# A change to a kernel

A Trainium2 kernel in Tile. Each change is traced through the code before it is run; then its result is given, and at the end why.

## The inputs

From the reference program:

~~~python
D_MODEL = 1024
BATCH = 1
SEQ = 1024
DEPTH = 1
CHUNK = 64
N_META = 16
EPS = 1e-6
POOL_GROUPS = 4
POOL_WINDOWS = (2, 4, 8, 16)
POOL_WIDTH = D_MODEL // 4
POOL_GDIM = POOL_WIDTH // POOL_GROUPS
CONV_WIDTH = D_MODEL // 4
CONV_KSIZE = 31
FOX_HEADS = 8
FOX_HEAD_DIM = 64
FOX_WIDTH = FOX_HEADS * FOX_HEAD_DIM
Q_BLOCK = 128
N_BRANCH = 3
IN_SPLITS = (POOL_WIDTH, CONV_WIDTH, CONV_WIDTH, FOX_WIDTH, FOX_WIDTH, FOX_WIDTH, FOX_HEADS, N_BRANCH * D_MODEL)
N_IN = sum(IN_SPLITS)
N_GROUPS = 4
EXPERTS_PER_GROUP = 4
N_EXPERTS = N_GROUPS * EXPERTS_PER_GROUP
TOP_K = 2
EXPERT_HIDDEN = D_MODEL // 4
MAX_STREAM_OFFSET = 4096
D_RNN = D_MODEL
LRU_BLOCK_W = 256
LRU_BLOCKS = D_RNN // LRU_BLOCK_W
CONV_W = 4
LRU_C = 8.0
MLA_HEADS = 16
V_HEAD = D_MODEL // MLA_HEADS
QK_NOPE = 64
QK_ROPE = 32
QK_HEAD = QK_NOPE + QK_ROPE
Q_LORA = 768
KV_LORA = 256
ROPE_THETA = 10000.0
N_BRANCH_2 = 2
IN_SPLITS_2 = (D_RNN, D_RNN, Q_LORA, KV_LORA, QK_ROPE, N_BRANCH_2 * D_MODEL)
def setup_inputs(seed=0):
    out = dict(first_inputs(seed))
    for name, value in second_inputs(seed + 1).items():
        if name != "x":
            out[name + "_2"] = value
    return out
def setup_inputs(seed=0):
    import zlib
    import numpy as np
    out = dict(_drawn_inputs(seed))
    spreads = {}
    factors = {'router_g_b': 3.791,
     'router_e_b': 6.258,
     'lru_ba_2': 54.642,
     'lru_bx_2': 33.655,
     'q_a_g_2': 4.033,
     'kv_a_g_2': 3.708,
     'q_norm_g_2': 4.871,
     'k_norm_g_2': 4.809,
     'router_group_b_2': 17.303,
     'router_expert_b_2': 13.926}
    for name, (base, spread) in spreads.items():
        noise = np.random.default_rng([zlib.crc32(name.encode()), seed]).standard_normal(out[name].shape)
        drawn = base * np.exp(spread * noise) if base else spread * noise
        out[name] = __import__('jax').numpy.asarray(drawn.astype(out[name].dtype))
    for name, factor in factors.items():
        out[name] = (out[name] * factor).astype(out[name].dtype)
    return out
~~~

## The kernel

This version passes the check below. Parts that the changes do not touch are left out, as marked.

~~~python
from contextlib import ExitStack
import numpy as np
import concourse.bass as bass
import concourse.tile as tile
from concourse import mybir
from concourse._compat import with_exitstack
F32 = mybir.dt.float32
F32R = mybir.dt.float32r
BF = mybir.dt.bfloat16
I32 = mybir.dt.int32
AF = mybir.ActivationFunctionType
OP = mybir.AluOpType
AX = mybir.AxisListType
PSUM = bass.MemoryType.PSUM
DRAM = bass.MemoryType.DRAM
T = 1024
D = 1024
# ... lines 18 to 36 left out
    def add(self, tag, gen, after=-1):
# ... lines 38 to 90 left out
class Kern:
    def __init__(self, ctx, tc, A, out, dbg=None):
        self.ctx, self.tc, self.A, self.out, self.dbg_out = ctx, tc, A, out, dbg or {}
        nc = self.nc = tc.nc
        self.te, self.ve, self.ac, self.gp, self.sy = nc.tensor, nc.vector, nc.scalar, nc.gpsimd, nc.sync
        ent = ctx.enter_context
        self.cst = ent(tc.tile_pool(name="cst", bufs=1))
        self.slab = ent(tc.tile_pool(name="slab", bufs=1))
# ... lines 99 to 108 left out
    def h(self, dt=F32):
        return self.slab.tile([128, 512], dt, name="s2", tag="s2", bufs=8)
    def p(self):
        return self.psp.tile([128, 512], F32, name="ps", tag="ps", bufs=8)
    def c(self, shape, dt=F32, name=None):
        self.nsm += 1
        return self.cst.tile(shape, dt, name=name or f"c{self.nsm}")
# ... lines 116 to 159 left out
        self.te.matmul(out, lhsT, rhs, start=start, stop=stop)
    def consts(self):
        ve, gp, A = self.ve, self.gp, self.A
# ... lines 163 to 167 left out
        self.idn = self.c([128, 128])
        ve.tensor_scalar(self.idn, jp[:, :128], 0.0, None, op0=OP.is_equal)
        self.idb = self.c([128, 128], BF)
        ve.tensor_copy(self.idb, self.idn)
# ... lines 172 to 181 left out
        gp.iota(self.io, pattern=[[1, 192]], base=0, channel_multiplier=0, allow_small_or_imprecise_dtypes=True)
        self.pcol = self.c([128, 1])
        gp.iota(self.pcol, pattern=[[1, 1]], base=0, channel_multiplier=1, allow_small_or_imprecise_dtypes=True)
        self.tid = self.c([128, 16])
        gp.iota(self.tid, pattern=[[0, 2], [1, 8]], base=0, channel_multiplier=0,
                allow_small_or_imprecise_dtypes=True)
# ... lines 188 to 190 left out
        self.sel = []
        for half in range(2):
# ... lines 193 to 199 left out
            self.sel.append(s)
# ... lines 201 to 220 left out
        ve = self.ve
# ... lines 222 to 233 left out
    def to_T(self, xs, half, g):
        for k in range(8):
            ps = self.p()
            for i in range(4):
                self.te.transpose(ps[:, i * 128:(i + 1) * 128], xs[i][:, k * 128:(k + 1) * 128], self.idn)
# ... lines 239 to 260 left out
        ps, o = self.p(), self.uo + 512 * half
# ... lines 262 to 266 left out
    def attn_max(self, H, half):
# ... lines 268 to 294 left out
        self.ve.tensor_reduce(m, mx, axis=AX.X, op=OP.max)
        yield HOLD if not off else -1
        ps = self.p()
        self.te.transpose(ps[:4, :128], m, self.idn)
# ... lines 299 to 301 left out
        row = qA[r:r + 1, half * 512:half * 512 + 512].rearrange("o (b q) -> o b q", b=4)
# ... lines 303 to 368 left out
    def pair_stream(self, units, side, lag):
        pend, later, blk = [], [], 0
        def pv(it):
# ... lines 372 to 375 left out
            for hh, H in enumerate(Hs):
                self.te.matmul(o[64 * hh:64 * hh + 64, c:], H["v"](j)[:rows], pf[:rows, hh, c:],
                               start=first, stop=last and not c, skip_group_check=True)
            if last and c:
                for hh in range(2):
                    self.te.matmul(o[64 * hh:64 * hh + 64, :], self.zb[:, 0:1].to_broadcast([128, 64]),
                                   self.zb[:, 0:1].to_broadcast([128, 512]), start=False, stop=True,
                                   skip_group_check=True)
# ... lines 384 to 443 left out
    def attn_sums(self, accs, rl):
        ps = self.p()
        for half in range(2):
            for hh in range(2):
                r = 32 * (2 * hh + half)
                self.te.matmul(ps[r:r + 32, :], self.ones32, accs[half][:, hh, :], start=True, stop=True,
                               skip_group_check=True)
# ... lines 451 to 458 left out
    def attn_norm(self, y, rr, out):
        for half in range(2):
            ps = self.p()
            self.te.matmul(ps, self.sel[half], rr, start=True, stop=True)
# ... lines 463 to 501 left out
    def u_one(self):
        A, te, ac, ve = self.A, self.te, self.ac, self.ve
# ... lines 504 to 523 left out
        for i in range(0, 4, 2):
# ... lines 525 to 528 left out
            for j in range(2):
# ... lines 530 to 532 left out
                for k in range(8):
                    te.transpose(P[k][:, o:o + 128], xt[:, k * 128:(k + 1) * 128], self.idn)
# ... lines 535 to 556 left out
        def rest():
# ... lines 558 to 568 left out
            for k in range(8):
                te.transpose(ps[:, k * NM:(k + 1) * NM], mt[:NM, k * 128:(k + 1) * 128], self.idn[:NM, :NM])
# ... lines 571 to 576 left out
            for k in range(8):
                ps = self.p()
                for i in range(4):
                    te.transpose(ps[:, i * 128:(i + 1) * 128], xs[4 + i][:, k * 128:(k + 1) * 128], self.idn)
# ... lines 581 to 587 left out
        A, ve, ac = self.A, self.ve, self.ac
# ... lines 589 to 619 left out
    def forget(self):
        fg, ve, ac = self.fgt, self.ve, self.ac
# ... lines 622 to 627 left out
        ve.tensor_tensor(w, w, x, op=OP.min)
        ac.activation(w, w, AF.Exp)
        self.log1p(w, u, l, z)
        ve.tensor_scalar(z, x, 0.0, None, op0=OP.min)
# ... lines 632 to 635 left out
        for b in range(9):
            rows = 128 if b < 8 else NM
            ps = self.p()
            self.te.transpose(ps[:8, :rows], lfv[:rows, b, :], self.idn[:rows, :rows])
# ... lines 640 to 642 left out
        on = self.t()
# ... lines 644 to 651 left out
        ve = self.ve
        ve.tensor_scalar(u, w, 1.0, None, op0=OP.add)
        self.ac.activation(l, u, AF.Ln)
        ve.tensor_scalar(u, u, -1.0, None, op0=OP.add)
        ve.tensor_scalar(z, u, 0.0, None, op0=OP.is_equal)
# ... lines 657 to 663 left out
        ac = self.ac
# ... lines 665 to 704 left out
        ac, ve = self.ac, self.ve
# ... lines 706 to 859 left out
        A, ac, ve = self.A, self.ac, self.ve
# ... lines 861 to 893 left out
        A, ac, ve, cw = self.A, self.ac, self.ve, self.cw
# ... lines 895 to 943 left out
        A, ac, ve = self.A, self.ac, self.ve
# ... lines 945 to 983 left out
        ac, ve = self.ac, self.ve
# ... lines 985 to 996 left out
                    ve.tensor_mul(m[:, sl], g[:, sl], ps)
                else:
                    ve.tensor_mul(g[:, sl], g[:, sl], ps)
                    ve.tensor_add(m[:, sl], m[:, sl], g[:, sl])
        def gate():
            pa, pb = self.projT(self.w())
            g = self.t()
            ac.activation(g[:, 0:512], pa, AF.Sigmoid)
            ac.activation(g[:, 512:1024], pb, AF.Sigmoid)
            return g
        self.ms = self.d([8, 128, T], F32, "ms1")
        mc = self.d([8, 128, T], F32, "mc1")
        zero = self.make_ys()
        for m in range(8):
            next(zero, None)
            next(zero, None)
            g = gate()
            mt = self.t()
            branch(self.w(), 0, self.ych, 4, g, True, mt)
            self.gp.dma_start(mc[m], mt[:, :T])
        self.ych = None
        for _ in zero:
            pass
        for m in range(8):
            if m == 7:
                self.mix_ahead(range(6))
            ga, gb = gate(), gate()
            mt = self.t()
            self.gp.dma_start(mt[:, :T], mc[m])
            W = self.w()
            side2.ensure("pool")
            side.ensure("conv")
            self.hook = None
            branch(W, 0, self.ya, 2, ga, False, mt)
            branch(W, 256, self.yb, 2, gb, False, mt)
            self.gp.dma_start(self.ms[m], mt[:, :T])
        self.ya = self.yb = None
    def ytile(self, W, o, ys, nk):
        wh, wl = W
        pa, pb = self.p(), self.p()
        for k in range(nk):
            ks = slice(o + k * 128, o + k * 128 + 128)
            for w, j in ((wh, 0), (wh, 1), (wl, 0)):
                f, e = k == 0 and w is wh and j == 0, k == nk - 1 and w is wl
                self.mm(pa, w[:, ks], ys[k][j][:, 0:512], f, e)
                self.mm(pb, w[:, ks], ys[k][j][:, 512:1024], f, e)
            if self.hook:
                self.hook(1280)
        return pa, pb
    def mix_load(self, wr_g, wr_e, br_g, br_e, g_ffn, E):
        R = 4 + E
        rw = self.slab.tile([128, 8, 36], F32, name="rw", tag="rw", bufs=1)
        self.sy.dma_start(rw[:, :, 0:4], wr_g.rearrange("(k p) e -> p k e", p=128))
        self.sy.dma_start(rw[:, :, 4:R], wr_e.rearrange("(k p) e -> p k e", p=128))
        rb = self.slab.tile([128, 36], F32, name="rb", tag="rb", bufs=1)
        self.bcast(br_g, 4, rb[:, 0:4])
        self.bcast(br_e, E, rb[:, 4:R])
        self.mw = (rw, rb, self.col(g_ffn, 8))
    def mix_st(self, half, ks):
        for k in ks:
            if k % 2 == 0:
                self.st.append(self.t())
            self.sy.dma_start(self.st[k // 2][:, (k % 2) * 512:(k % 2) * 512 + 512],
                              self.ms[k][:, half * 512:half * 512 + 512])
    def mix_ahead(self, ks):
        self.st = []
        self.mix_st(0, ks)
        self.LD, self.LS = 3, 1
        self.w_ahead()
    def mix_out(self, resid, g_ffn, lay, tag):
        ac, ve, te = self.ac, self.ve, self.te
        E = lay.E
        R = 4 + E
        rw, rb, gc = self.mw
        self.mw = None
        L = self.slab.tile([128, 8, 36], F32, name="L", tag="L", bufs=1)
        vs = self.d([T, D], F32, "vs" + tag)
        self.hk = []
        def part(k, mg):
            st = self.st
# ... lines 1077 to 1082 stand in the diff
                vT = self.t()
                for q in range(2):
                    ps = self.p()
                    for k in range(4):
                        kk = 4 * q + k
                        te.transpose(ps[:, k * 128:(k + 1) * 128], h[:, kk * 128:(kk + 1) * 128], self.idn)
                    ac.activation(vT[:, q * 512:(q + 1) * 512], ps, AF.Copy)
                vs.append(vT)
            yield
            ps = self.p()
# ... lines 1093 to 1107 stand in the diff
            self.sy.dma_start(h[:, :D], resid[i * 128:i * 128 + 128, :])
            self.hk.append(h)
        def step(k, i, ps):
            o = (i % 4) * 128
            wh, wl = W[k]
            mh, ml = mg[k][:, o:o + 128], mg[k][:, 512 + o:640 + o]
            for j, (m_, w) in enumerate(((mh, wh), (mh, wl), (ml, wh))):
                f, e = k == 0 and j == 0, k == 7 and j == 2
                self.mm(ps[0], m_, w[:, 0:512], f, e)
                self.mm(ps[1], m_, w[:, 512:1024], f, e)
        G, tail = 3, self.tail
        self.tail = None
        mg, W, pend, nxt = [], [], [], []
        def prep(k):
            part(k, mg)
            W.append(self.w())
        self.mix_st(0, range(2 * len(self.st), 7))
        for i in range(G):
            row(i)
        P = [(self.p(), self.p()) for _ in range(G)]
        prep(0)
        prep(1)
        for k in range(8):
            if k == 5:
                self.mix_st(0, [7])
            if k < 6:
                prep(k + 2)
            for i in range(G):
                step(k, i, P[i])
            if k in (0, 3) and tail:
                tail.pop(0)()
        tail, self.st = None, []
        self.mix_st(1, range(8))
        gb = self.t()
        self.bcast(g_ffn, D, gb)
        ve.tensor_tensor(rw[:, :, :R], rw[:, :, :R], gc[:, :, None].to_broadcast([128, 8, R]), op=OP.mult)
        rest = []
        def evac(i, p0, p1):
            h = self.hk[i]
            rs = slice(i * 128, i * 128 + 128)
            ve.tensor_add(h[:, 0:512], h[:, 0:512], p0)
            ve.tensor_add(h[:, 512:1024], h[:, 512:1024], p1)
            v = self.t()
            if i == 7:
                self.gp.tensor_tensor(v[:, :D], h[:, :D], gb[:, :D], op=OP.mult)
                yield
            ss = self.s(1)
            self.sumsq(h[:, :D], ss)
            if i == 7:
                yield
            r = self.rstd(ss, D, 1)
            if i == 7:
                pend[0][2] = r
                yield
            if i == 7:
                v, hg = self.t(), v
                ac.activation(v[:, :D].rearrange("t (k p) -> t k p", k=8), hg[:, :D].rearrange("t (p k) -> t k p", k=8),
                              AF.Copy, scale=r)
            else:
                ve.scalar_tensor_tensor(v[:, :D].rearrange("t (k p) -> t k p", k=8),
                                        h[:, :D].rearrange("t (p k) -> t k p", k=8), r,
                                        gb[:, :D].rearrange("t (p k) -> t k p", k=8), op0=OP.mult, op1=OP.mult)
            self.gp.dma_start(vs[rs, :], v[:, :D])
            if i < 7:
                pend.append((i, h, r))
            yield
        row(G)
        next(evac(0, *P.pop(0)))
        for i in range(G, 8):
            n = (0, 2, 2, 2, 1)[i - G]
            todo, pend = router(pend[:n]) if n else None, pend[n:]
            if i < 7:
                row(i + 1)
            ps = self.p(), self.p()
            for k in range(8):
                step(k, i, ps)
                if n and k in ((1, 2, 3) if i == 7 else (1, 4, 6)):
                    next(todo, None)
                if i == 6 and k in (4, 7):
                    next(ch, None)
# ... lines 1188 to 1226 left out
        return vs, self.route(L, lay, R_, tag)
    def choose(self, L, lay, t0, t1, R):
        ac, ve, te = self.ac, self.ve, self.te
# ... lines 1230 to 1232 left out
        arena, at = self.t(), [0]
# ... lines 1234 to 1264 left out
        ve.scalar_tensor_tensor(es, ohs[0], NEG, es, op0=OP.mult, op1=OP.add)
# ... lines 1266 to 1272 left out
            ve.tensor_tensor(R["S"][:, t + 1, :], R["S"][:, t, :], R["Ab"][:, t, :], op=OP.add)
        if t1 == 8:
            ve.tensor_copy(R["S"][:, 9, :], R["S"][:, 8, :])
# ... lines 1276 to 1298 left out
        E, sm, ve, gp = lay.E, self.slab, self.ve, self.gp
        R = {}
# ... lines 1301 to 1313 left out
        gp.tensor_scalar(up, self.pcol, float(E), None, op0=OP.is_ge)
        gp.tensor_scalar(R["wc"], up, 127.0, 1.0, op0=OP.mult, op1=OP.add)
        gp.tensor_scalar(pm, up, float(-E), None, op0=OP.mult)
        gp.tensor_tensor(pm, pm, self.pcol, op=OP.add)
# ... lines 1318 to 1336 left out
        ve, te = self.ve, self.te
# ... lines 1338 to 1351 left out
        ve.tensor_scalar(cmp, kr, kc, None, op0=OP.is_gt)
        ve.tensor_reduce(pos, cmp, axis=AX.X, op=OP.add)
        ve.tensor_scalar(perm, self.io[:E2, :E], pos, R["wc"][:E2], op0=OP.is_equal, op1=OP.mult)
        ps = self.p()
# ... lines 1356 to 1366 left out
    def route_rest(self, L, lay, R, tag, r, tr, ar, bt):
        ac, ve, te, gp = self.ac, self.ve, self.te, self.gp
# ... lines 1369 to 1385 left out
        ve.tensor_scalar(nov, nov, 0.0, 127.0, op0=OP.max, op1=OP.add)
# ... lines 1387 to 1391 left out
        ps = self.p()
# ... lines 1393 to 1399 left out
        ps = self.p()
        for j in range(4):
            te.matmul(ps[:, j * E:j * E + E], c4[:, j:j + 1].to_broadcast([E, 128]), self.idn[:E, :E],
                      start=True, stop=True)
        at = self.t()
        tab = at[:, :4 * E].rearrange("p (q e) -> p q e", e=E)
        ve.tensor_copy(at[:, :4 * E], ps[:, :4 * E])
        ps = None
# ... lines 1408 to 1424 left out
        ve.tensor_tensor(cap, rk, cap, op=OP.is_ge)
# ... lines 1426 to 1453 left out
        ps = self.p()
# ... lines 1455 to 1462 left out
        ps = None
# ... lines 1464 to 1469 left out
        ve.tensor_reduce(pg, dg, axis=AX.X, op=OP.add)
# ... lines 1471 to 1473 left out
        ve.tensor_scalar(q, d, 1.0, None, op0=OP.add)
# ... lines 1475 to 1482 left out
        ve.tensor_reduce(ei, cmp, axis=AX.X, op=OP.add)
# ... lines 1484 to 1486 left out
        ve.tensor_scalar(p4, self.pcol, 4.0, None, op0=OP.mult)
# ... lines 1488 to 1494 left out
        r.update(slot=slot, nr=nr, lix=lix, cw=cw, wi=wi)
# ... lines 1496 to 1516 left out
    def moe(self, r, vs, late=None):
        ac, ve, te, gp = self.ac, self.ve, self.te, self.gp
# ... lines 1519 to 1522 left out
        def gather(b):
            XG[b] = []
            for j, (s, n) in enumerate(lay.units(b)):
                x = self.t()
                gp.indirect_dma_start(out=x[:n, :D], out_offset=None, in_=vs,
                                      in_offset=bass.IndirectOffsetOnAxis(ap=r["idx"][:n, j, b:b + 1], axis=0))
                XG[b].append((x[:n], self.idn[:n, :n], s, n))
        def xT(b):
            X[b] = []
            for x, idn, s, n in XG.pop(b):
                if n <= small:
                    xx = self.t(F32R)[:, :16 * n].rearrange("p (k j n) -> p k j n", k=8, j=2)
                    ps = self.p()
                    for k in range(8):
                        te.transpose(ps[:, k * n:(k + 1) * n], x[:, k * 128:(k + 1) * 128], idn)
# ... lines 1538 to 1544 left out
                for q in range(0, 8, m):
                    ps, w = self.p(), min(m, 8 - q) * n
                    for k in range(q, min(q + m, 8)):
                        te.transpose(ps[:, (k - q) * n:(k - q + 1) * n], x[:, k * 128:(k + 1) * 128], idn)
# ... lines 1549 to 1582 left out
        def hT(b):
            HT[b] = []
            for h, s, n in Hn.pop(b):
                ps = self.p()
                for k in range(2):
                    te.transpose(ps[:, k * n:(k + 1) * n], h[:n, 256 + k * 128:256 + (k + 1) * 128], self.idn[:n, :n])
# ... lines 1589 to 1644 left out
    def moe_rest(self, r, vs, ys, w1, w3, w2):
        ac, ve, te, gp = self.ac, self.ve, self.te, self.gp
# ... lines 1647 to 1654 left out
        with self.tc.For_i(0, n, 1) as i:
# ... lines 1656 to 1659 left out
            gather(x[:, :D], vs, ix[:, 0:1])
            xh, xl = self.t(F32R), self.t(F32R)
            for q in range(2):
                ps = self.p()
                for k in range(4):
                    kk = 4 * q + k
                    te.transpose(ps[:, k * 128:(k + 1) * 128], x[:, kk * 128:(kk + 1) * 128], self.idn)
# ... lines 1667 to 1684 left out
            for k in range(2):
                te.transpose(ps[:, k * 128:(k + 1) * 128], h[:, 256 + k * 128:256 + (k + 1) * 128], self.idn)
# ... lines 1687 to 1755 left out
    def join(self, r, ys):
        A, ve, ac, te = self.A, self.ve, self.ac, self.te
# ... lines 1758 to 1832 left out
        def turn(p, L):
            o = 256 * p
            P = [self.p() for _ in range(4)]
            for c in range(2):
# ... lines 1837 to 1842 left out
                for k in range(8):
                    z = (k % 2) * 256 + c * 128
                    te.transpose(P[k // 2][:, z:z + 128], h[:, k * 128:(k + 1) * 128], self.idn)
# ... lines 1846 to 1905 left out
        A, ac, ve = self.A, self.ac, self.ve
# ... lines 1907 to 1912 left out
        ve.tensor_tensor(w, w, lam, op=OP.min)
# ... lines 1914 to 2030 left out
    def rotary(self):
        A, ac, ve, lt = self.A, self.ac, self.ve, self.lt
# ... lines 2033 to 2075 left out
        self.rt = [tab(b, gqn, o, lt[:, j * 128:(j + 1) * 128]) for j, (b, o) in enumerate(tabs4)]
        rk = [tab(b, gkn, o, rkt[:, j * 128:(j + 1) * 128]) for j, (b, o) in enumerate(tabs4)]
        return rk
    def latents(self):
        A, ac, ve = self.A, self.ac, self.ve
        gq = self.col(A["q_a_g_2"][0], 6)
        gv = self.col(A["kv_a_g_2"][0], 2)
        lt = self.lt = self.t()
# ... lines 2084 to 2108 left out
        kp = lt[:, 768:1024].rearrange("p (t c) -> p t c", t=8)
        sk = [self.s(4, tag="lk", bufs=2) for _ in range(2)]
        kt = [self.t(), self.t()]
        def fin(half):
# ... lines 2113 to 2117 left out
            for c in range(2):
# ... lines 2119 to 2121 left out
                for i in range(4):
                    self.te.transpose(ps[:, i * 128:i * 128 + 128],
                                      kt[half][:, i * 256 + c * 128:i * 256 + c * 128 + 128], self.idn)
# ... lines 2125 to 2129 left out
        for i in range(8):
# ... lines 2131 to 2142 left out
            if i == 3:
# ... lines 2144 to 2149 left out
                ss = self.s(8, tag="lt", bufs=2)
                ve.tensor_copy(ss, ps[:, :16].rearrange("p (t o) -> p t o", o=2)[:, :, 0])
                self.rq = lt[:, 1024:1032]
# ... lines 2153 to 2162 left out
        self.kr = lt[:, 512:768].rearrange("p (t c) -> p t c", t=8)
        self.rope(ve, kp[:, :, 0:16], kp[:, :, 16:32], rk, self.kr[:, :, 0:16], self.kr[:, :, 16:32], 8, 16)
        q = self.h()
        ve.tensor_mul(q[:, :256], lt[:, 768:1024], lt[:, 768:1024])
        self.kss = lt[:, 1040:1048]
# ... lines 2168 to 2186 left out
        ve.tensor_tensor(o1, v[0], v[1], op=OP.subtract)
        ve.tensor_tensor(o2, v[2], v[3], op=OP.add)
    def q_kv(self):
        ac, ve, gp = self.ac, self.ve, self.gp
# ... lines 2191 to 2194 left out
        pend, at = [], []
# ... lines 2196 to 2307 left out
        S = {}
# ... lines 2309 to 2351 left out
        self.kvc = self.lt = self.rt = self.kr = self.kss = self.rq = None
# ... lines 2353 to 2359 left out
    def prep_two(self, RW, SE, h, half, Hs):
        ac, ve = self.ac, self.ve
# ... lines 2362 to 2372 left out
        for src, a, b in ((raw[0], "kA", "kB"), (raw[1], "qA", "qB")):
            ps = self.p()
            for i in range(4):
                o = i * 192 + hh * 96
                self.te.transpose(ps[:96, i * 128:(i + 1) * 128], src[:, o:o + 96], self.idn)
# ... lines 2378 to 2391 left out
        ve, gp = self.ve, self.gp
# ... lines 2393 to 2419 left out
    def run(self):
# ... lines 2421 to 2440 left out
        vs, b1["r"] = self.mix_out(A["x"][0], A["norm2_g"][0], l1, "1")
# ... lines 2442 to 2444 left out
        ys = self.moe(b1["r"], vs, gains)
        self.moe_rest(b1["r"], vs, ys, A["exp_w1"][0], A["exp_w3"][0], A["exp_w2"][0])
# ... lines 2447 to 2456 left out
        vs, b2["r"] = self.mix_out(self.x2, A["norm_ffn_g_2"][0], l2, "2")
        self.LS, self.LD = MLS, MLD
        ys = self.moe(b2["r"], vs)
        self.moe_rest(b2["r"], vs, ys, A["w_gate_2"][0], A["w_up_2"][0], A["w_down_2"][0])
# ... lines 2461 to 2489 left out
~~~

## The check

Each version is built for the chip and then run in the instruction-level simulator with its race detector on. The run must end, and the outputs must be finite and agree with the reference within bounds. A version can fail by a data race, a semaphore race, a deadlock, NaN or inf, wrong values, a read of memory that it has not written, or a refusal by the build. The simulator fills memory that was never written with NaN and refuses most reads of bytes that still belong to an earlier tile. Tile gives a tile its slot at its first write; tiles of one tag take their slots in the order in which the code first writes them, while other ready work may be reordered; a deadlock over slots is found when the kernel is built. The race detector takes semaphore waits and drains, with what follows from them, as order. Queue order serves between TensorE's matmuls and transposes, except in the row-tile case below; on another engine it does not order a compute instruction's write after an earlier compute instruction's read, whatever the distance. It also counts as data races, when nothing orders them, two engines on one PSUM bank and 32-partition quadrant, reads included; two matmuls from different row tiles of one tiling mode into one bank and quadrant; and two Pool instructions in which different Q7 cores both read or both write the same 16 partitions, the cores being counted from each operand's start partition. A wait on an engine's compute instruction covers its earlier compute instructions. Most reads of SBUF or PSUM bytes last written under another tensor's name are refused, padding included.

## Change 1, to the kernel above

~~~diff
--- before.py
+++ after.py
@@ -1077,6 +1077,8 @@
             t = self.t(F32R)
             self.split(st[k // 2][:, (k % 2) * 512:(k % 2) * 512 + 512], t[:, 0:512], t[:, 512:1024])
             mg.append(t)
+        CW = 32 if R <= 32 else 64
+        NC = 128 // CW
         def router(todo):
             vs = []
             for i, h, r in todo:
@@ -1093,15 +1095,24 @@
             n = len(vs) * 128
             for j, vT in enumerate(vs):
                 for k in range(8):
-                    te.matmul(ps[:R, j * 128:j * 128 + 128], rw[:, k, :R], vT[:, k * 128:(k + 1) * 128],
-                              start=k == 0, stop=k == 7)
+                    o = k % NC * CW
+                    te.matmul(ps[o:o + R, j * 128:j * 128 + 128], rw[:, k, :R], vT[:, k * 128:(k + 1) * 128],
+                              start=k < NC, stop=k >= 8 - NC, skip_group_check=True)
             vs = vT = None
             lt = self.h()
-            ac.activation(lt[:R, :n], ps[:R, :n], AF.Copy)
+            for c in range(NC):
+                o = c * CW
+                if c % 2:
+                    ve.tensor_copy(lt[o:o + R, :n], ps[o:o + R, :n])
+                else:
+                    ac.activation(lt[o:o + R, :n], ps[o:o + R, :n], AF.Copy)
             yield
             ps = self.p()
             for j, (i, h, r) in enumerate(todo):
-                te.transpose(ps[:, j * 64:j * 64 + R], lt[:R, j * 128:j * 128 + 128], self.idn[:R, :R])
+                for c in range(NC):
+                    o = c * CW
+                    te.matmul(ps[:, j * 64:j * 64 + R], lt[o:o + R, j * 128:j * 128 + 128], self.idn[o:o + R, o:o + R],
+                              start=c == 0, stop=c == NC - 1)
                 ve.scalar_tensor_tensor(L[:, i, :R], ps[:, j * 64:j * 64 + R], r, rb[:, :R], op0=OP.mult, op1=OP.add)
         def row(i):
             h = self.t()
~~~

### Trace

1. The diff, hunk by hunk.
- Hunk 1: adds `CW = 32 if R <= 32 else 64` and `NC = 128 // CW`. No instruction.
- Hunk 2a: the router matmuls write `ps[o:o + R, j*128:...]` with `o = k % NC * CW`, `start=k < NC`, `stop=k >= 8 - NC`, `skip_group_check=True`. One PSUM tile of tag "ps".
- Hunk 2b: the single ScalarE copy into `lt` (tag "s2") becomes NC copies. Even c goes to ScalarE and odd c to VectorE, each on partitions `o:o + R`.
- Hunk 2c: the single transpose becomes NC accumulating matmuls with `lt[o:o + R, ...]` as lhsT and `self.idn[o:o + R, o:o + R]` as rhs, into `ps[:, j*64:j*64 + R]` of a second "ps" tile.

2. Values of R. `R = 4 + E`. The reference has N_EXPERTS = 16, so R = 20, CW = 32, NC = 4. `rw`, `rb` and `L` are 36 wide, which allows E = 32, R = 36, CW = 64, NC = 2. The lines that build `l1` and `l2` are left out, so both cases are traced.

3. First matmul group, R = 20, j = 0.
- k = 0: o = 0, start True, stop False.
- k = 1, 2, 3: o = 32, 64, 96, start True.
- k = 4: o = 0, start False, stop True (4 >= 4).
- k = 7: o = 96, stop True.
Each column tile sums chunks k and k + 4. Does the start at k = 1 clear the bits of the group opened at k = 0? The Trainium skill, page "PSUM — Partial Sum Buffer", states that the start flag clears only the bank on the quadrants written, and that groups in different quadrants are independent. Partitions 32..51 lie in quadrant 1 alone, so quadrant 0 keeps its bits and k = 4 accumulates.

4. Same group, j = 1. k = 0 starts on columns 128..255 of quadrant 0 and clears that quadrant's bits over the bank. The j = 0 group there stopped at k = 4, and only bits are cleared, so columns 0..127 keep their sums. For R = 36: o = 0, 64, 0, 64, ...; start for k = 0, 1; stop for k = 6, 7. Partitions 0..35 cover quadrants 0 and 1, partitions 64..99 cover quadrants 2 and 3, which are disjoint. The sums are right in both cases.

5. Row tiles in this group. Both operands, `rw[:, k, :R]` and `vT[:, ...]`, span 128 partitions from 0, so every matmul has row position 0. Only the column tile varies, with outputs starting at 0, 32, 64, 96, which are the permitted positions. Queue order serves between these TensorE instructions.

6. Copies out of PSUM, R = 20, n = 256 for two entries.
- c = 0: ScalarE reads `ps[0:20, :256]`.
- c = 1: VectorE reads `ps[32:52, :256]`.
- c = 2: ScalarE reads `ps[64:84, :256]`.
- c = 3: VectorE reads `ps[96:116, :256]`.
Do two engines meet on one bank and quadrant? ScalarE uses quadrants 0 and 2, VectorE quadrants 1 and 3, so they do not. For R = 36, ScalarE has quadrants 0–1 and VectorE 2–3, again apart. Against TensorE, each copy reads columns `:n`, which include what the last matmul of its quadrant wrote, so its read-after-write wait covers all matmuls into that quadrant. Every element read was written in steps 3 and 4. Both engines may read PSUM and write fp32 to SBUF.

7. Writes to `lt`. The tile is [128, 512] fp32. Partitions 0..19, 32..51, 64..83 and 96..115 are written over columns `:n`. The second group reads `lt[o:o + R, j*128:j*128 + 128]` with j < len(todo), which is inside those rectangles. Partitions 20..31 and the like stay unwritten, and the slices exclude them. The count of "s2" and "ps" tiles is the same as before, so slot pressure is unchanged.

8. `self.idn[o:o + R, o:o + R]`. `consts` writes the whole [128, 128] tile through `ve.tensor_scalar(self.idn, jp[:, :128], 0.0, None, op0=OP.is_equal)`. A diagonal block of an identity is an R × R identity, and it starts at partition o like the lhsT. The product is `lt[o:o+R, cols].T`, shape [128, R], matching the output slice. Summed over c it gives the sum of all 8 chunks, so the arithmetic matches the old form.

9. Second group, row positions, R = 20, j = 0.
- c = 0: operands on partitions 0..19, row tile 0, start True.
- c = 1: partitions 32..51, row tile 32.
- c = 2: partitions 64..83, row tile 64.
- c = 3: partitions 96..115, row tile 96, stop True.
The Trainium skill, page "TensorE: Matmul & The Clock Gate", states that the row position follows from where the operands start in SBUF, and that matmuls in distinct row groups run concurrently. All four have K = 20 and M = 128, hence one tiling mode. All four write `ps[:, 0:20]`: one bank, all four quadrants, the same columns.

10. Is anything ordering c = 0 against c = 1? They stand next to each other on the TensorE queue. c = 0 waits on the ScalarE copy of `lt[0:20]`; c = 1 waits on the VectorE copy of `lt[32:52]`. Could that VectorE copy follow from matmul c = 0? It depends on the first matmul group and possibly on the ScalarE copy, all issued before the second group. No wait on c = 0's completion therefore reaches c = 1 by that path. Tile gives two TensorE instructions on one PSUM tile queue order only, and the check excludes queue order across row tiles. Giving each row tile its own PSUM tile would avoid the conflict, but here `ps = self.p()` is called once, ahead of both loops.

11. The finding. Matmuls c = 0 and c = 1 come from different row tiles of one tiling mode and write one bank and quadrant with nothing between them. The check names this as a data race. The Trainium skill, page "PSUM — Partial Sum Buffer", records that such a pair raises the collision error on trn2. For R = 36 the pair is row 0 and row 64 with K = 36, which conflicts the same way. The old transpose used row tile 0 only, so the conflict is new.

12. Remaining places. `ve.scalar_tensor_tensor(L[:, i, :R], ...)` for j = 0 reads the bank that the j = 1 matmuls write; these are two engines on one tile, which Tile serializes by bank. The second group has no `skip_group_check`, and its flags form a regular group: start at c = 0, stop at c = NC − 1, one output slice. Whether the builder objects to a group whose row tile changes, or to position 96, the Trainium skill does not say.

13. Weighing. Steps 3 to 8 close on values, written bytes and slots. The conflict of steps 9 to 11 arises at the first router call, in the first `mix_out`, on every schedule and for either R. A refusal by the build would come earlier, but no printed line establishes one. The version is expected to fail with a data race on the PSUM bank of the second router group.

Verdict before the run: it fails with a data race (chance of passing: 7 in 100).

### Result

The version failed with a data race.

~~~text
PsumBankConflict: PSUM bank conflict (core 0): PE WRITE(ps_6429) and the earlier PE WRITE(ps_6429) both use PSUM bank 3, partitions 0-31, and nothing orders them: the earlier instruction is PE instruction #4016 and engine PE is only synchronized with PE instructions through #4003. PSUM collision: two Tensor Engine matmuls from different row tiles (stationary operands at SBUF partitions 0 and 32, tiling mode 32x128) write the same PSUM bank quadrant (partitions 0-127 and 0-127) without ordering. The PE array runs different row tiles of one tiling mode concurrently; on trn2 this is NRT error 1004 (PSUM_COLLISION) at 4 or more fp32 columns per matmul and silently wrong sums at 1-2 columns.
Prior Instruction I-6430 :  PE Matmult wait:S[Activation_49]>=474 out=[dt.float32@ps_6429_set:[[512, 128], [1, 20]]] in=[dt.float32@c2_74_set:[[128, 20], [1, 20]], dt.float32@s2_6412_set:[[512, 20], [1, 128]]] start_tensor_calc=True stop_tensor_calc=False tile_size=(32, 128) tile_position=(0, 0)  update:S[PE_49]++1
Current Instruction I-6431 :  PE Matmult wait:S[DVE_49]>=596 out=[dt.float32@ps_6429_set:[[512, 128], [1, 20]]] in=[dt.float32@c2_74_set+4128:[[128, 20], [1, 20]], dt.float32@s2_6412_set+16384:[[512, 20], [1, 128]]] start_tensor_calc=False stop_tensor_calc=False tile_size=(32, 128) tile_position=(32, 0)  update:S[PE_49]++1
~~~

## Trying a fix

Steps 9 to 11 found this: I-6430 and I-6431 are matmuls c = 0 and c = 1, at row positions 0 and 32, both writing `ps_6429`, bank 3. The repair puts all NC matmuls on full-height operands in one row tile, with `lt`'s unwritten partitions zeroed.

~~~diff
--- before.py
+++ after.py
@@ -1101,4 +1101,5 @@
             vs = vT = None
             lt = self.h()
+            ve.memset(lt[:, :n], 0.0)
             for c in range(NC):
                 o = c * CW
@@ -1112,5 +1113,5 @@
                 for c in range(NC):
                     o = c * CW
-                    te.matmul(ps[:, j * 64:j * 64 + R], lt[o:o + R, j * 128:j * 128 + 128], self.idn[o:o + R, o:o + R],
+                    te.matmul(ps[:, j * 64:j * 64 + R], lt[:, j * 128:j * 128 + 128], self.idn[:, o:o + R],
                               start=c == 0, stop=c == NC - 1)
                 ve.scalar_tensor_tensor(L[:, i, :R], ps[:, j * 64:j * 64 + R], r, rb[:, :R], op0=OP.mult, op1=OP.add)
~~~

With K = 128 every matmul of the second group has row position 0, so queue order serves. `self.idn[:, o:o + R]` picks partitions `o:o + R` of `lt`, and the sum over c is unchanged. The memset writes the gaps, so that the full-height reads meet no bytes that still belong to an earlier tile; Tile orders it before the copies. No tile is added. The remaining risks are a fault later in the run that the first one hid, and a router choice that flips on the new order of the sums. Chance of passing: 86 in 100.

The patched version passed the check.

The run confirms that the race is gone and that the zeroed, full-height form agrees with the reference within bounds; it was not run on a chip. The patch cures the fault: each of the NC matmuls now has row position 0. It gives up the overlap of row tiles in the second group and makes the copies into `lt` wait for the memset. The first group's column packing stays.

## Why change 1 failed

The rule that decides the case comes from the message and from the Trainium skill, page "PSUM — Partial Sum Buffer", which agree: matmuls from different row tiles of one tiling mode may not write one bank and quadrant unordered, even inside one accumulation group. Before the change, one `te.transpose` per entry read `lt[:R]`, so a single row tile protected these lines.

A chip would be harmed: the message puts error 1004 at 4 or more fp32 columns per matmul, and these write 20.

The trace in hindsight. Steps 9 to 11 decided it, and they hold. Step 12 is wrong about position 96: the Trainium skill, page "TensorE: Matmul & The Clock Gate", lists 0, 32, 64 and 96 as the start partitions that a tile position follows.

Step 2 took E from `N_EXPERTS` because the lines building `l1` and `l2` are left out; the 20-wide operands confirm R = 20 for the failing call. Step 8 relied on the left-out `jp` for an identity, and the patched version's agreement with the reference bears that out. The doubt of step 12 over the builder is settled: the failing version was built, changing row tiles and position 96 included. "In the first `mix_out`" in step 13 is likely, but the message does not name the call. Neither run shows whether the R = 36 case occurs.

To carry over. When a change slices matmul operands at different SBUF start partitions (0, 32, 64, 96), list each matmul's row position and output bank: different row tiles of one tiling mode writing one bank and quadrant need a wait or an explicit drain between them, or separate PSUM tiles, or operands moved to one row tile, even inside one accumulation group.
